# A change to a kernel

A Trainium2 kernel in raw Bass. Each change is traced through the code before it is run; then its result is given, and at the end why.

## The inputs

From the reference program:

~~~python
D_MODEL = 1024
BATCH = 1
SEQ = 2048
DEPTH = 2
DEC_BATCH = 8
DEC_SEQ = 1
PAST_LEN = 8192
PAGE_SIZE = 128
MIX_WIDTH = D_MODEL
A_HEADS = 8
A_HEAD_DIM = MIX_WIDTH // 2 // A_HEADS
A_WIDTH = A_HEADS * A_HEAD_DIM
Q_BLOCK = 128
B_GROUPS = 8
B_WIDTH = MIX_WIDTH - A_WIDTH
B_GROUP_DIM = B_WIDTH // B_GROUPS
B_CHUNK = 128
C_HEADS = 4
C_WIDTH = MIX_WIDTH
C_HEAD_DIM = C_WIDTH // C_HEADS
C_CHUNK = 128
CONV_W = 4
N_ATTN_LAYERS = (DEPTH + 1) // 2
N_MLSTM_LAYERS = DEPTH // 2
EVEN_COLS = 4 * A_WIDTH + A_HEADS + 3 * B_WIDTH
ODD_COLS = 3 * C_WIDTH + 2 * C_HEADS
EPS = 1e-6
kernel_name = "fox_gmlp_mlstm_hybrid_step"
F32 = jnp.float32
~~~

The reference program's inputs, by name, type and shape:

~~~text
x_prompt: float32 [1, 2048, 1024]
x_sample: float32 [8, 1, 1024]
cache_k: float32 [1, 640, 128, 8, 64]
cache_v: float32 [1, 640, 128, 8, 64]
cache_logf: float32 [1, 640, 128, 8]
state_c: float32 [1, 8, 4, 256, 256]
state_n: float32 [1, 8, 4, 256]
state_m: float32 [1, 8, 4]
state_conv: float32 [1, 8, 3, 1024]
page_table: int32 [8, 64]
norm_g: float32 [2, 1024]
final_g: float32 [1024]
even_w_in: float32 [1, 1024, 3592]
even_b_f: float32 [1, 8]
gmlp_ln_g: float32 [1, 512]
gmlp_ln_b: float32 [1, 512]
gmlp_w_s: float32 [1, 8, 128, 128]
gmlp_b_s: float32 [1, 8, 128]
even_w_out: float32 [1, 1024, 1024]
odd_w_in: float32 [1, 1024, 3080]
odd_b_i: float32 [1, 4]
odd_b_f: float32 [1, 4]
conv_w: float32 [1, 4, 1024]
conv_b: float32 [1, 1024]
mlstm_w_q: float32 [1, 4, 256, 256]
mlstm_w_k: float32 [1, 4, 256, 256]
mlstm_w_v: float32 [1, 4, 256, 256]
mlstm_norm_g: float32 [1, 1024]
mlstm_skip: float32 [1, 1024]
odd_w_out: float32 [1, 1024, 1024]
~~~

## The kernel

This version passes the check below. Parts that the changes do not touch are left out, as marked.

~~~python
import concourse.bass as bass
from concourse import mybir
from contextlib import ExitStack
F32 = mybir.dt.float32
BF16 = mybir.dt.bfloat16
I32 = mybir.dt.int32
ALU = mybir.AluOpType
ACT = mybir.ActivationFunctionType
AX = mybir.AxisListType
P = 128
D = 1024
KC = D // P
SEQ = 2048
NT = SEQ // P
NB = 8
PAGES = 64
N_PHYS = 640
AH, AD = 8, 64
AW = AH * AD
# ... lines 20 to 60 left out
def even_project(nc, io, keep):
    with ExitStack() as stack:
# ... lines 63 to 86 left out
        pages = s.sb("pages", [1, NB * PAGES], I32)
# ... lines 88 to 97 left out
        with ExitStack() as st2:
            s2 = Scope(nc, st2, "ep0")
            loads = s2.sems("x vec ws pages")
# ... lines 101 to 108 left out
            def _(sp):
                sp.dma_start(xs, io["x_sample"]).then_inc(loads["x"], 16)
                sp.dma_start(w_s_in[:], io["gmlp_w_s"].rearrange("g t s -> t g s")).then_inc(loads["ws"], 16)
                for k in range(KC):
                    sp.dma_start(w[:, k, :], io["even_w_in"][k * P:(k + 1) * P, :]).then_inc(w_in[k], 16)
                sp.dma_start(pages[:], io["page_table"].rearrange("(o b) p -> o (b p)", o=1)).then_inc(loads["pages"], 16)
                sp.wait_ge(loads["pages"], 16)
# ... lines 116 to 125 left out
            def _(pool):
# ... lines 127 to 130 left out
                nc.gpsimd.memset(keep["scores"][:, :, :, PAGES:PAGES + 1], NEG).then_inc(const, 1)
# ... lines 132 to 147 left out
                pool.wait_ge(loads["ws"], 16)
# ... lines 149 to 159 left out
            def _(act):
                act.dma_start(g_row[:], io["norm_g"][0, :].partition_broadcast(P)).then_inc(loads["vec"], 16)
                act.dma_start(ln_g[:], io["gmlp_ln_g"].partition_broadcast(P)).then_inc(loads["vec"], 16)
                act.dma_start(ln_b[:], io["gmlp_ln_b"].partition_broadcast(P)).then_inc(loads["vec"], 16)
                act.dma_start(b_f[:], io["even_b_f"].partition_broadcast(P)).then_inc(loads["vec"], 16)
                with nc.allow_non_contiguous_dma(reason="small vectors"):
                    act.dma_start(b_sT[:], io["gmlp_b_s"].rearrange("g t -> t g")).then_inc(loads["vec"], 16)
                    act.dma_start(w00[:], io["gmlp_w_s"][:, 0, 0].partition_broadcast(NB)).then_inc(loads["vec"], 16)
                    act.dma_start(b0[:], io["gmlp_b_s"][:, 0].partition_broadcast(NB)).then_inc(loads["vec"], 16)
# ... lines 169 to 172 left out
                act.wait_ge(loads["x"], 16)
# ... lines 174 to 189 left out
            def _(dve):
                dve.wait_ge(loads["vec"], 7 * 16)
# ... lines 192 to 243 left out
        with ExitStack() as st2:
# ... lines 245 to 254 left out
            GROUPS = 16
            USES = GROUPS // 4
            def tiles(eng, body):
                with eng.Fori(0, NT // 2 - 1) as i:
                    body(i * 2, i, 0, False)
                    body(i * 2 + 1, i, 1, False)
                body(NT - 2, NT // 2 - 1, 0, False)
                body(NT - 1, NT // 2 - 1, 1, True)
            @block.sync
            def _(sp):
# ... lines 265 to 269 left out
                sp.dma_start(x_in[0][:], io["x_prompt"][0:P, :]).then_inc(ld["x0"], 16)
                sp.dma_start(q_bc[0][:], io["q_sample"][0, :].partition_broadcast(P)).then_inc(ld["qb0"], 16)
                def body(t, pair, r, last):
                    n = 1 - r
                    if not last:
                        wait_stage(sp, st["turned"], t, back=1)
                        nxt = pair + r
                        sp.dma_start(x_in[n][:], io["x_prompt"][bass.ds((t + 1) * P, P), :]).then_inc(ld[f"x{n}"], 16)
                        wait_stage(sp, st["scored"], t, back=1)
                        sp.dma_start(q_bc[n][:], io["q_sample_flat"][bass.ds(nxt * AW, AW)].partition_broadcast(P)).then_inc(ld[f"qb{n}"], 16)
                    for g in range(GROUPS):
                        wait_stage(sp, fr[g % 4], t, per_tile=USES, nth=g // 4)
                        for j in range(2):
                            page = sp.value_load(pages[0:1, bass.ds(t * 32 + (2 * g + j), 1)], min_val=0, max_val=N_PHYS - 1)
                            sp.dma_start(kpage[g % 4][:, j, :], io["cache_k"][bass.ds(page * P, P), :]).then_inc(ld[f"kp{g % 4}"], 16)
                    wait_stage(sp, st["mixed"], t)
                    sp.dma_start(io["mix_scratch"][bass.ds(t * P, P), :], mixed[:]).then_inc(out["mixed"], 16)
                tiles(sp, body)
                wait_dma(sp, out["mixed"], NT - 1)
# ... lines 289 to 305 left out
            def _(act):
# ... lines 307 to 322 left out
                def body(t, pair, r, last):
# ... lines 324 to 338 left out
                    for n, buf, scale in (("q", q_sb, AD ** -0.5), ("k", k_sb, 1.0), ("v", v_sb, 1.0)):
# ... lines 340 to 343 left out
                        act.dma_start(io[f"{n}_prompt"][bass.ds(t * P, P), :], buf[:]).then_inc(out[n], 16)
# ... lines 345 to 347 left out
                for n in ("q", "k", "v"):
                    wait_dma(act, out[n], NT - 1)
            @block.vector
            def _(dve):
# ... lines 352 to 365 left out
                def body(t, pair, r, last):
# ... lines 367 to 373 left out
                    def total(g):
# ... lines 375 to 378 left out
                        dst = keep["scores"][:, bass.ds(pair, 1), :, first:first + 2].rearrange("p a h g -> p (a g) h")
                        op = nc.vector.tensor_reduce(dst, kpage[i][:].rearrange("p j (h d) -> p j h d", h=AH), AX.X, ALU.add)
                        op.then_inc(fr[i], 1)
                    def tile_ops():
# ... lines 383 to 389 left out
                        yield nc.vector.tensor_tensor(keep["fg"][:, bass.ds(t, 1), :].rearrange("p a h -> p (a h)"), SM[:, 0:AH], b_f[:], ALU.add).then_inc(st["fg_out"], 1)
# ... lines 391 to 419 left out
                    for g in range(GROUPS):
# ... lines 421 to 466 left out
def decode_softmax(nc, io, keep):
    HG = AH * PAGES
    with ExitStack() as st:
# ... lines 470 to 474 left out
        run_t = s.sb("run_t", [P, AH * NT])
        idx = s.sb("idx", [P, 4], I32)
        pz, sz = s.sb("pz", [P, NT * AH]), s.sb("sz", [NB, AH])
        plf, slf = s.sb("plf", [P, NT, AH]), s.sb("slf", [NB, AH])
        plf_h = s.sb("plf_h", [P, AH, NT])
        pincl = s.sb("pincl", [P, AH * NT])
# ... lines 481 to 485 left out
        loads = s.sems("idx rows")
# ... lines 487 to 497 left out
        def _(sp):
            with nc.allow_non_contiguous_dma(reason="512 page numbers"):
                sp.dma_start(idx[:], io["page_table"].rearrange("b g -> (b g)").rearrange("(i p) -> p i", p=P)).then_inc(loads["idx"], 16)
# ... lines 501 to 509 left out
            with nc.allow_non_contiguous_dma(reason="64 scores"):
                sp.dma_start(scores[0:1, :, :, PAGES], io["self_row"].rearrange("(o b) h -> o b h", o=1)).then_inc(back, 16)
            sp.wait_ge(step.sem, len(step.names))
            with nc.allow_non_contiguous_dma(reason="64 weights"):
                sp.dma_start(io["self_row"].rearrange("(o b) h -> o b h", o=1), scores[0:1, :, :, PAGES]).then_inc(stored, 16)
# ... lines 515 to 519 left out
        def _(pool):
            pool.wait_ge(loads["idx"], 16)
            for i in range(4):
                pool.indirect_dma_start(out=rows[:, i, :], out_offset=None, in_=io["cache_logf"],
                                        in_offset=bass.IndirectOffsetOnAxis(ap=idx[:, i:i + 1], axis=0)).then_inc(loads["rows"], 16)
            nc.gpsimd.memset(run[:], 1.0).then_inc(run_ready, 1)
            pool.wait_ge(run_ready, 1)
            nc.gpsimd.memset(run[:].rearrange("p (n g) -> p n g", g=PAGES)[:, :, 0:1], 0.0).then_inc(run_ready, 1)
            nc.gpsimd.memset(run_t[:], 1.0).then_inc(run_ready, 1)
            pool.wait_ge(run_ready, 3)
            nc.gpsimd.memset(run_t[:].rearrange("p (h t) -> p h t", t=NT)[:, :, 0:1], 0.0).then_inc(run_ready, 1)
        @block.scalar
        def _(act):
# ... lines 533 to 547 left out
            nc.scalar.activation(keep["negc"][:].rearrange("p t h -> p h t"), B[0][:, 0:P].rearrange("p (h t) -> p h t", t=NT), ACT.Copy, scale=-1.0).then_inc(step.sem, 1)
# ... lines 549 to 551 left out
        def _(dve):
# ... lines 553 to 561 left out
            l4 = later[:].rearrange("p b (h g) -> p (b h) g", g=PAGES)
            nc.vector.tensor_copy(total[:], l4[:, :, PAGES - 1:PAGES].rearrange("p n g -> p (n g)")).then_inc(step.sem, 1)
            step.wait(dve, "prompt_h")
            nc.vector.tensor_tensor(l4, total[:].unsqueeze(2).to_broadcast([P, NB * AH, PAGES]), l4, ALU.subtract)
# ... lines 566 to 571 left out
            for b in range(NB):
                op = nc.vector.tensor_tensor(scores[:, b, :, 0:PAGES], scores[:, b, :, 0:PAGES], B[b][:].rearrange("p (h g) -> p h g", h=AH), ALU.add)
# ... lines 574 to 582 left out
            nc.vector.tensor_tensor(flat, flat, B[2][:, 0:NB * AH].unsqueeze(2).to_broadcast([P, NB * AH, PAGES + 1]), ALU.subtract).then_inc(step.sem, 1)
# ... lines 584 to 588 left out
            nc.vector.tensor_tensor(flat, flat, total[:].unsqueeze(2).to_broadcast([P, NB * AH, PAGES + 1]), ALU.mult).then_inc(step.sem, 1)
        @block.tensor
        def _(pe):
            pe.wait_ge(loads["rows"], 64)
# ... lines 593 to 599 left out
                nc.tensor.matmul(B[b][:], keep["after"][:], lf[:, b, :], start=True, stop=False)
# ... lines 601 to 611 left out
def attend(nc, io, keep):
    with ExitStack() as st:
        s = Scope(nc, st, "at")
# ... lines 615 to 617 left out
        UN = GR * HP
        KT = s.sb("KT", [P, HP, SEQ])
        QT = [s.sb(f"QT{i}", [P, 512]) for i in range(3)]
        V = s.sb("V", [P, NT, AW])
# ... lines 622 to 626 left out
        xh = [s.sb(f"xh{i}", [P, 512]) for i in range(2)]
        vpage = [s.sb(f"vpage{i}", [P, 2, AW]) for i in range(2)]
        spage = [s.sb(f"spage{i}", [P, 2, AW]) for i in range(3)]
# ... lines 630 to 641 left out
        cres = s.sb("cres", [P, NT, 2, HP])
        mpart = s.sb("mpart", [P, 4, 2, GR])
        nm = s.sb("nm", [P, 4, 2])
        pages = s.sb("pages", [NB, PAGES], I32)
        S1 = s.ps("S1", (P, 2, 512))
        S2 = s.ps("S2", (P, 2, 512))
        O, D, Y, T = (s.ps(n) for n in "ODYT")
        const, c_const = s.sem("const"), s.sem("c_const")
        pages_in = s.sem("pages_in")
        staged = [s.sem(f"staged{i}") for i in range(3)]
        v_in = [s.sem(f"v_in{i}") for i in range(GR)]
        vp_in = [s.sem(f"vp_in{i}") for i in range(2)]
        sp_in = [s.sem(f"sp_in{i}") for i in range(3)]
        x_got = [s.sem(f"x_got{i}") for i in range(2)]
        x_put = [s.sem(f"x_put{i}") for i in range(2)]
        q_scored, maxed = s.sem("q_scored"), s.sem("maxed")
        lowered, limited = s.sem("lowered"), s.sem("limited")
        c_split = s.sem("c_split")
        k_scored, exped, used = s.sem("k_scored"), s.sem("exped"), s.sem("used")
        turned, evac = s.sem("turned"), s.sem("evac")
        o_free, inverted, gated, summed = s.sem("o_free"), s.sem("inverted"), s.sem("gated"), s.sem("summed")
        projected, h_ready = s.sem("projected"), s.sem("h_ready")
        weighed, added, paged, masked = s.sem("weighed"), s.sem("added"), s.sem("paged"), s.sem("masked")
        def count(u):
            return 4 * (u // HP + 1)
        first = [0]
        for u in range(UN):
            first.append(first[-1] + count(u))
        STEPS = first[UN]
        TAIL = 8
        unit_of = [u for u in range(UN) for _ in range(count(u))]
        def slot1(n):
            u = unit_of[n]
            qi, b = divmod(n - first[u], u // HP + 1)
            return u, qi, b, 512 if b < u // HP else (qi + 1) * P
        def slot2(i):
            u = unit_of[i]
            j = i - first[u]
            lo = P * max(0, j - 4 * (u // HP))
            return u, j, lo, 512 - lo
        p1_end = []
        for u in range(UN):
            window = count(u) - 1
            for n in range(count(u)):
                ahead = count(u + 1) if u + 1 < UN else 0
                p1_end.append(first[u + 1] + min(ahead, -(-(n + 1) * ahead // window)))
        y_at = [range(0) for _ in range(STEPS + TAIL)]
        for g in range(GR - 1):
            start, room = first[4 * (g + 1)] + 3, 2 * count(4 * (g + 1)) - 3
            for k in range(8):
                i = start + k * room // 8
                y_at[i] = range(8 * g + k, 8 * g + k + 1)
        for k in range(TAIL):
            y_at[STEPS + k] = range(8 * (GR - 1) + k, 8 * (GR - 1) + k + 1)
        turns = [("k", t, 0) for t in range(4)] + [("c", g, 0) for g in range(GR)] + [("q", u, 0) for u in range(2)] + [("m", 0, 0)]
        t_end = [len(turns)]
        def pe_us(i):
            if i >= STEPS:
                return 7.2
            p1 = p1_end[i] - (p1_end[i - 1] if i else first[1])
            return slot2(i)[3] * 3.9 / 1000 + 0.3 + 1.2 * p1 + 7.1 * len(y_at[i])
        PAIRS = NB * PAGES // 4
        GROUPS = PAIRS // 2
        SEQ_P, SEQ_G = PAIRS // NB, GROUPS // NB
        whole = sum(pe_us(i) for i in range(STEPS + TAIL - 3))
        so_far, d_end, s_end = 0.0, [], []
        closed = [STEPS + TAIL] * NB
        nd = ns = nb = 0
        for i in range(STEPS + TAIL):
            so_far += pe_us(i)
            ready = sum(i > c for c in closed)
            while nd < min(PAIRS, round(PAIRS * so_far / whole)) and nd <= SEQ_P * (ready + 1):
                nd += 1
            while ns < min(GROUPS, int(GROUPS * so_far / whole)) and ns < SEQ_G * (ready + 1):
                ns += 1
            d_end.append(nd)
            s_end.append(ns)
            if nb < NB and nd >= SEQ_P * (nb + 1) and i and s_end[i - 1] >= SEQ_G * (nb + 1):
                closed[nb] = i
                nb += 1
# ... lines 722 to 731 stand in the diff
            if i < STEPS:
                u, j = slot2(i)[:2]
                g, hp = u // HP, u % HP
                events = [("q", u + 2, 0)] if u + 2 < UN else []
                if hp == 0:
                    events = [("x", 4 * g + t, 0) for t in range(4)] + events
                elif hp < 3 and g + 1 < GR:
                    events = [("k", 4 * g + 2 + 2 * hp + t, 0) for t in range(2)] + events
                if hp >= 2:
                    events = events + [("x", 4 * g + 2 * hp - 4 + t, 1) for t in range(2)]
                here += events[j * len(events) // count(u):(j + 1) * len(events) // count(u)]
            here += [("d", b, 0) for b in range(NB) if closed[b] + 1 == i]
            turns += here
            t_end.append(len(turns))
            if i == STEPS or i and i < STEPS and i == first[unit_of[i]]:
                late[i] = [len(turns)]
                turns.append(("z", (unit_of[i] if i < STEPS else UN) - 1, 0))
                t_end[-1] = len(turns)
            if i < STEPS and i + 1 == first[unit_of[i] + 1] and unit_of[i] + 1 < UN:
                late[i].append(len(turns))
                turns.append(("m", unit_of[i] + 1, 0))
                t_end[-1] = len(turns)
        turns += [("d", b, 0) for b in range(NB) if closed[b] + 1 == STEPS + TAIL]
        TE = len(turns)
        d_turn = {a: e for e, (kind, a, _) in enumerate(turns) if kind == "d"}
        m_turn = {a: e for e, (kind, a, _) in enumerate(turns) if kind == "m"}
        z_turn = {a: e for e, (kind, a, _) in enumerate(turns) if kind == "z"}
        x_turn = {(a, h): e for e, (kind, a, h) in enumerate(turns) if kind == "x"}
        q_turn = {a: e for e, (kind, a, _) in enumerate(turns) if kind == "q"}
        k_turn = {a: e for e, (kind, a, _) in enumerate(turns) if kind == "k"}
        loads = [e for e, (kind, _, _) in enumerate(turns) if kind in "kqx"]
        load_no = {e: n for n, e in enumerate(loads)}
        def y_bank(y):
            k = y - 8 * (GR - 1)
            return (Y[:], S1[:, 0, :], S1[:, 1, :], S2[:, 0, :])[k % 4 if k > 0 else 0]
        main = st.enter_context(ExitStack())
        block = main.enter_context(nc.Block())
        @block.sync
        def _(sp):
            sp.dma_start(pages[:], io["page_table"]).then_inc(pages_in, 16)
            sp.wait_ge(pages_in, 16)
            def page(k, dst, sem):
                at = sp.value_load(pages[k // PAGES:k // PAGES + 1, k % PAGES:k % PAGES + 1], min_val=0, max_val=N_PHYS - 1)
                sp.dma_start(dst, io["cache_v"][bass.ds(at * P, P), :]).then_inc(sem, 16)
            def weighed_pair(d):
                if d >= 2:
                    sp.wait_ge(added, d - 1)
                    if (d - 2) % SEQ_P == SEQ_P - 1:
# ... lines 780 to 800 stand in the diff
            nc.gpsimd.memset(pc[:], 0.0).then_inc(c_const, 1)
            nc.gpsimd.memset(ones_bf[:], 1.0).then_inc(const, 1)
            nc.gpsimd.memset(m_qk[:], 0.0).then_inc(const, 1)
            nc.gpsimd.memset(m_kq[:], 0.0).then_inc(const, 1)
            nc.gpsimd.memset(own_head[:], 0.0).then_inc(const, 1)
            pool.wait_ge(const, 4)
            n = 4
            for strip in range(4):
                rows = slice(32 * strip, 32 * strip + 32)
                nc.gpsimd.affine_select(out=own_head[rows, :], in_=own_head[rows, :], compare_op=ALU.not_equal, fill=1.0,
                                        base=0, pattern=[[-1, AH]], channel_multiplier=1).then_inc(const, 1)
                n += 1
            pool.wait_ge(const, n)
            for hh in range(2):
                rows = slice(64 * hh, 64 * hh + 64)
                for half in range(2):
                    nc.gpsimd.affine_select(out=m_qk[rows, half, :], in_=m_qk[rows, half, :], compare_op=ALU.is_ge, fill=NEG,
                                            base=-64 * half, pattern=[[1, P]], channel_multiplier=-1).then_inc(const, 1)
                    nc.gpsimd.affine_select(out=m_kq[rows, half, :], in_=m_kq[rows, half, :], compare_op=ALU.is_ge, fill=NEG,
                                            base=64 * half, pattern=[[-1, P]], channel_multiplier=1).then_inc(const, 1)
                    n += 2
                for hp in range(HP):
                    nc.gpsimd.affine_select(out=sel[rows, hp, :], in_=ones_bf[rows, :], compare_op=ALU.is_ge, fill=0.0,
                                            base=-3 * hp, pattern=[[0, P]], channel_multiplier=1).then_inc(const, 1)
                    n += 1
            pool.wait_ge(const, n)
            for hh in range(2):
                rows = slice(64 * hh, 64 * hh + 64)
                for hp in range(HP):
                    nc.gpsimd.affine_select(out=sel[rows, hp, :], in_=sel[rows, hp, :], compare_op=ALU.is_ge, fill=0.0,
                                            base=3 * hp + 2, pattern=[[0, P]], channel_multiplier=-1).then_inc(const, 1)
            def stage_in(n):
                kind, t, half = turns[loads[n]]
                if n >= 3:
                    pool.wait_ge(turned, loads[n - 3] + 1)
                if kind == "q":
                    g, hp = t // HP, t % HP
                    pool.dma_start(stage[n % 3][:].rearrange("p (t c) -> p t c", t=4),
                                   io["q_prompt"][512 * g:512 * g + 512, P * hp:P * hp + P].rearrange("(t p) c -> p t c", p=P)).then_inc(staged[n % 3], 16)
                else:
                    source = {"k": io["k_prompt"], "x": io["mix_scratch"][:, AW * half:AW * half + AW]}[kind]
# ... lines 842 to 873 stand in the diff
                kind, a, half = turns[e]
                act.wait_ge(turned, e + 1)
                if kind == "d":
                    nc.scalar.activation(keep["s_dec"][:, 4 * a:4 * a + 4], T[:, 0:4], ACT.Copy).then_inc(evac, 1)
                elif kind == "z":
                    if a:
                        act.wait_ge(gated, a)
                    nc.scalar.activation(rc[:], T[:], ACT.Ln).then_inc(evac, 1)
                    act.wait_ge(evac, e + 1)
                    nc.scalar.activation(rc[:], rc[:], ACT.Exp, scale=-1.0).then_inc(inverted, 1)
                elif kind == "m":
                    nc.scalar.activation(mT[a % 2][:], T[:], ACT.Copy).then_inc(evac, 1)
                elif kind == "q":
                    nc.scalar.activation(QT[a % 3][:], T[:], ACT.Copy).then_inc(evac, 1)
                elif kind == "c":
                    nc.scalar.activation(cT[:, 512 * a:512 * a + 512], T[:], ACT.Copy).then_inc(evac, 1)
                else:
                    at = slice((a % 4) * P, (a % 4 + 1) * P)
                    if kind == "x" and a // 4 >= 2 - half:
                        act.wait_ge(projected, 8 * (a // 4 - 1 + half))
                    if kind == "k":
                        dst = KT[:, :, a * P:(a + 1) * P]
                    else:
                        dst = yB[:, :, at] if half else yA[(a // 4) % 2][:, :, at]
                    nc.scalar.activation(dst, T[:].rearrange("p (k n) -> p k n", k=4), ACT.Copy).then_inc(evac, 1)
            def exp(i):
                u, j, lo, n = slot2(i)
                act.wait_ge(k_scored, 2 * (i + 1))
                if i >= 2:
                    act.wait_ge(used, 2 * (i - 1))
                    act.wait_ge(summed, i - 1)
# ... lines 905 to 915 stand in the diff
                for e in range(t_end[i], t_end[i + 1]):
                    if e not in held:
# ... lines 918 to 925 stand in the diff
            c_piece = lambda n: cpc.rearrange("p t (a c) -> p t a c", a=2)[:, :, :, n:3 * HP:3]
            m_piece = lambda n: pc[:].rearrange("p t (a c) -> p t a c", a=2)[:, :, :, n]
            nc.vector.memset(D[:], 0.0).then_inc(masked, 1)
            dve.wait_ge(c_const, 2)
            nc.vector.tensor_copy(c_piece(0), by_pair(keep["negc"][:])).then_inc(c_split, 1)
            dve.wait_ge(c_split, 1)
            nc.vector.tensor_tensor(cres[:], by_pair(keep["negc"][:]), c_piece(0), ALU.subtract).then_inc(c_split, 1)
            dve.wait_ge(c_split, 2)
            nc.vector.tensor_copy(c_piece(1), cres[:]).then_inc(c_split, 1)
            dve.wait_ge(c_split, 3)
            nc.vector.tensor_tensor(cres[:], cres[:], c_piece(1), ALU.subtract).then_inc(c_split, 1)
            dve.wait_ge(c_split, 4)
            nc.vector.tensor_copy(c_piece(2), cres[:]).then_inc(c_split, 1)
            def maximum(n):
                u, qi, b, width = slot1(n)
                dve.wait_ge(q_scored, 2 * (n + 1))
                if n == first[u] and u:
                    dve.wait_ge(lowered, u)
                nc.vector.tensor_reduce(mpart[:, qi, :, b], S1[:, :, 0:width], AX.X, ALU.max).then_inc(maxed, 1)
                if n + 1 == first[u + 1]:
                    limit(u)
            def limit(u):
                g = u // HP
                dve.wait_ge(maxed, first[u + 1])
                if u:
                    dve.wait_ge(limited, 5 * u)
                nc.vector.tensor_reduce(nm[:], mpart[:, :, :, 0:g + 1], AX.X, ALU.max, negate=True).then_inc(lowered, 1)
                dve.wait_ge(lowered, u + 1)
                if u:
                    dve.wait_ge(turned, m_turn[u - 1] + 1)
                nc.vector.tensor_copy(m_piece(0), nm[:]).then_inc(limited, 1)
                dve.wait_ge(limited, 5 * u + 1)
                nc.vector.tensor_tensor(nm[:], nm[:], m_piece(0), ALU.subtract).then_inc(limited, 1)
                dve.wait_ge(limited, 5 * u + 2)
                nc.vector.tensor_copy(m_piece(1), nm[:]).then_inc(limited, 1)
                dve.wait_ge(limited, 5 * u + 3)
                nc.vector.tensor_tensor(nm[:], nm[:], m_piece(1), ALU.subtract).then_inc(limited, 1)
                dve.wait_ge(limited, 5 * u + 4)
                nc.vector.tensor_copy(m_piece(2), nm[:]).then_inc(limited, 1)
            def gate(u):
                g, hp = u // HP, u % HP
                rows = yA[g % 2][:, hp, :]
                dve.wait_ge(used, 2 * first[u + 1])
                dve.wait_ge(evac, x_turn[4 * g + 3, 0] + 1)
                nc.vector.scalar_tensor_tensor(rows, O[:], 0.5, rows, ALU.mult, ALU.mult).then_inc(o_free, 1)
            def normalise(u):
                rows = yA[(u // HP) % 2][:, u % HP, :]
                dve.wait_ge(o_free, u + 1)
                dve.wait_ge(inverted, u + 1)
                nc.vector.tensor_tensor(rows, rows, rc[:], ALU.mult).then_inc(gated, 1)
            def add_up(i):
                u, j, lo, n = slot2(i)
                dve.wait_ge(exped, 2 * (i + 1))
                if j == 0:
                    if u:
                        dve.wait_ge(turned, z_turn[u - 1] + 1)
                    nc.vector.tensor_copy(psum[:], PT[i % 2][:]).then_inc(summed, 1)
                else:
                    dve.wait_ge(summed, i)
                    nc.vector.tensor_tensor(psum[:, :, lo:512], psum[:, :, lo:512], PT[i % 2][:, :, 0:n], ALU.add).then_inc(summed, 1)
            def page_pair(d):
                b, p = d // SEQ_P, 4 * (d % SEQ_P)
                w = keep["scores"][:, b, :, p:p + 2].rearrange("p h j -> p j h").unsqueeze(3).to_broadcast([P, 2, AH, AD])
                split = lambda ap: ap.rearrange("p j (h d) -> p j h d", h=AH)
                here = vpage[d % 2][:]
                dve.wait_ge(vp_in[d % 2], 32 * (d // 2 + 1))
                if d % SEQ_P == 0:
                    if b:
                        dve.wait_ge(added, d)
                    nc.vector.tensor_tensor(split(acc[:]), split(here), w, ALU.mult).then_inc(added, 1)
                else:
                    nc.vector.tensor_tensor(split(here), split(here), w, ALU.mult).then_inc(weighed, 1)
                    dve.wait_ge(weighed, d - b)
                    dve.wait_ge(added, d)
                    nc.vector.tensor_tensor(here if d % SEQ_P == SEQ_P - 1 else acc[:], acc[:], here, ALU.add).then_inc(added, 1)
            def pick_heads(b):
                dve.wait_ge(paged, 4 * SEQ_G * (b + 1))
                if b == 0:
                    dve.wait_ge(const, 4 + 4 + 8 + 16)
                else:
# ... lines 1006 to 1008 left out
            def residual(y):
                dve.wait_ge(projected, y + 1)
                dve.wait_ge(x_got[y % 2], 16 * (y // 2 + 1))
                nc.vector.tensor_tensor(xh[y % 2][:], xh[y % 2][:], y_bank(y), ALU.add).then_inc(h_ready, 1)
            for n in range(first[1]):
                maximum(n)
            for i in range(STEPS + TAIL):
                todo = list(range(p1_end[i - 1] if i else first[1], p1_end[i])) if i < STEPS else []
                for n in todo[:1]:
                    maximum(n)
                if 1 <= i <= STEPS:
                    add_up(i - 1)
                if 1 < i < STEPS and i - 1 == first[unit_of[i - 1]]:
                    normalise(unit_of[i - 1] - 1)
                for d in in_step(d_end, i):
# ... lines 1024 to 1027 left out
                if i == STEPS or i and i < STEPS and i == first[unit_of[i]]:
                    gate((unit_of[i] if i < STEPS else UN) - 1)
                if i == STEPS:
# ... lines 1031 to 1033 left out
                for y in y_at[i]:
                    residual(y)
        @block.tensor
        def _(pe):
            halves = (slice(0, 64), slice(64, 128))
            def turn(e):
                kind, a, half = turns[e]
                if e:
                    pe.wait_ge(evac, e)
                if kind == "d":
# ... lines 1044 to 1050 left out
                elif kind == "z":
# ... lines 1052 to 1054 left out
                elif kind == "m":
# ... lines 1056 to 1058 left out
                elif kind == "c":
# ... lines 1060 to 1123 left out
            def strips(g):
# ... lines 1125 to 1127 left out
                for r in range(2):
                    n = 2 * g + r
                    pe.wait_ge(sp_in[n % 3], 32 * (n // 3 + 1))
                for strip in range(4):
                    n, j = 2 * g + strip // 2, strip % 2
                    p = (4 * n + 2 + j) % PAGES
                    op = nc.tensor.matmul(D[32 * strip:32 * strip + AH, :], keep["scores"][:, b, :, p], spage[n % 3][:, j, :],
                                          start=g % SEQ_G == 0, stop=g % SEQ_G == SEQ_G - 1, skip_group_check=True)
                    op.then_inc(paged, 1)
            def project(y):
# ... lines 1138 to 1141 left out
                if y % 8 == 0:
                    pe.wait_ge(gated, HP * (g + 1))
                    pe.wait_ge(evac, x_turn[4 * g + 3, 1] + 1)
                    if g == GR - 1:
                        pe.wait_ge(exped, 2 * STEPS)
                        pe.wait_ge(maxed, STEPS)
                need = y if y <= 8 * (GR - 1) else max(8 * (GR - 1) + 1, y - 3)
                if need:
                    pe.wait_ge(h_ready, need)
# ... lines 1151 to 1153 left out
            for e in range(t_end[0] - 1):
# ... lines 1155 to 1157 left out
            turn(t_end[0] - 1)
            for i in range(STEPS):
# ... lines 1160 to 1163 left out
                for e in range(t_end[i], t_end[i + 1]):
                    if e not in late[i]:
                        turn(e)
                for y in y_at[i]:
                    project(y)
                for g in in_step(s_end, i):
# ... lines 1170 to 1176 left out
            product(STEPS - 1)
            for i in range(STEPS, STEPS + TAIL):
                for e in range(t_end[i], t_end[i + 1]):
                    turn(e)
                for g in in_step(s_end, i):
                    strips(g)
                for y in y_at[i]:
                    project(y)
            for e in range(t_end[STEPS + TAIL], TE):
# ... lines 1186 to 1235 left out
def mlstm(nc, io, keep):
    with ExitStack() as st:
# ... lines 1238 to 1250 left out
        with ExitStack() as st2:
# ... lines 1252 to 1278 left out
            loads, const = s2.sem("loads"), s2.sem("const")
# ... lines 1280 to 1296 left out
            def tiles(eng, body):
                body(0, first=True)
                with eng.Fori(1, NT - 1) as t:
                    body(t)
                body(NT - 1, last=True)
# ... lines 1302 to 1305 left out
            def _(sp):
                sp.sem_inc(ld["x"], 16 * LEAD)
                sp.sem_inc(y_stored, 16 * LEAD)
                sp.dma_start(x[:], io["h1"][0:P, :]).then_inc(ld["x"], 16)
# ... lines 1310 to 1317 left out
                def body(t, first=False, last=False):
                    if not last:
                        wait_stage(sp, q["p_xT"], t)
                        sp.dma_start(x[:], io["h1"][bass.ds((t + 1) * P, P), :]).then_inc(ld["x"], 16)
                    wait_stage(sp, q["d_y"], t)
                    sp.dma_start(io["y2"][bass.ds(t * P, P), :], sz[:]).then_inc(y_stored, 16)
# ... lines 1324 to 1326 left out
                with nc.allow_non_contiguous_dma(reason="small outputs"):
                    sp.dma_start(io["n_prompt"].rearrange("o (h c p) -> p (o h) c", p=P, c=2), state[:, :, :, CD]).then_inc(last_out, 16)
                    wait_stage(sp, q["d_m"], NT - 1)
# ... lines 1330 to 1333 left out
                wait_dma(sp, y_stored, NT - 1)
            @block.gpsimd
            def _(pool):
# ... lines 1337 to 1347 left out
                pool.wait_ge(loads, 16 * 10)
# ... lines 1349 to 1363 left out
            def _(act):
                act.dma_start(g_row[:], io["norm_g"][1, :].partition_broadcast(P)).then_inc(loads, 16)
                act.dma_start(ngh[:], io["norm_c"].partition_broadcast(P)).then_inc(loads, 16)
                act.dma_start(skiph[:], io["skip"].partition_broadcast(P)).then_inc(loads, 16)
                act.dma_start(b_if[:, 0:CH], io["odd_b_i"].partition_broadcast(P)).then_inc(loads, 16)
                act.dma_start(b_if[:, CH:2 * CH], io["odd_b_f"].partition_broadcast(P)).then_inc(loads, 16)
                with nc.allow_non_contiguous_dma(reason="convolution weights by channel"):
                    act.dma_start(cb[:], io["conv_b"].rearrange("(c p) -> p c", p=P)).then_inc(loads, 16)
                    for j in range(4):
                        act.dma_start(cw[:, :, j], io["conv_w"][j, :].rearrange("(c p) -> p c", p=P)).then_inc(loads, 16)
# ... lines 1374 to 1396 left out
                act.wait_ge(loads, 16 * 10)
# ... lines 1398 to 1465 left out
            def _(dve):
                begin(dve, "msq xn d_cv0 d_cv1 d_cv2 d_cv carried d_sz d_g8 d_lf d_bb d_gg d_M d_ml d_dd d_wlh d_m d_skip d_sm d_num "
                           "d_den d_den2 d_dinv d_hc d_st d_mv d_var d_hn d_A d_B d_E d_y d_c")
                dve.wait_ge(loads, 16 * 10)
# ... lines 1470 to 1574 left out
            def _(pe):
# ... lines 1576 to 1683 left out
                wait_stage(pe, q["d_c"], NT - 1, per_tile=8)
# ... lines 1685 to 1689 left out
        with ExitStack() as st2:
# ... lines 1691 to 1726 left out
            PAIRS = [(b, h) for b in range(NB) for h in range(CH)]
            @block.sync
            def _(sp):
# ... lines 1730 to 1754 left out
                for i in range(len(PAIRS)):
# ... lines 1756 to 1758 left out
                    if old >= 0 and old + SLOTS < len(PAIRS):
                        sp.wait_ge(c_out[old % SLOTS], 16 * (old // SLOTS + 1))
                        sp.dma_start(C[old % SLOTS], state[old + SLOTS]).then_inc(c_in[old % SLOTS], 16)
                for i in range(SLOTS):
                    sp.wait_ge(c_out[i], 16 * len(PAIRS[i::SLOTS]))
# ... lines 1764 to 1782 left out
            def _(act):
# ... lines 1784 to 1813 left out
                for i, (b, h) in enumerate(PAIRS):
# ... lines 1815 to 1824 left out
            def _(dve):
# ... lines 1826 to 1876 left out
                for i, (b, h) in enumerate(PAIRS):
# ... lines 1878 to 1882 left out
                dve.wait_ge(updated, len(PAIRS))
# ... lines 1884 to 1911 left out
            def _(pe):
# ... lines 1913 to 1953 left out
                for i, (b, h) in enumerate(PAIRS):
# ... lines 1955 to 1962 left out
def finish(nc, io, keep, w, w_in):
    LAST = NT
    with ExitStack() as st:
# ... lines 1966 to 1974 left out
        loads = s.sem("loads")
        ld = s.sems("y0 y1 h0 h1")
# ... lines 1977 to 1979 left out
        def tiles(eng, body):
            with eng.Fori(0, NT // 2 - 1) as i:
                body(i * 2, i, 0)
                body(i * 2 + 1, i, 1)
            body(NT - 2, NT // 2 - 1, 0)
            body(NT - 1, NT // 2 - 1, 1)
            body(LAST, NT // 2, 0, n=NB)
# ... lines 1987 to 1990 left out
        def _(sp):
# ... lines 1992 to 1997 left out
            sp.dma_start(g_row[:], io["final_g"].partition_broadcast(P)).then_inc(loads, 16)
            def gated(t, r, n=P):
                wait_stage(sp, q["turned"], t, back=2)
                sp.dma_start(y[r][0:n, :], io["y2_sample"] if n == NB else io["y2"][bass.ds(t * P, P), :]).then_inc(ld[f"y{r}"], 16)
            def residual(t, r, n=P):
                wait_stage(sp, q["ssq"], t, back=2)
                sp.dma_start(h[r][0:n, :], io["h1_sample"] if n == NB else io["h1"][bass.ds(t * P, P), :]).then_inc(ld[f"h{r}"], 16)
            residual(0, 0)
            def body(t, pair, r, n=P):
# ... lines 2007 to 2011 left out
                dst = io["y_sample"] if n == NB else io["y_prompt"][bass.ds(t * P, P), :]
                sp.dma_start(dst, o[r][0:n, :]).then_inc(out[f"o{r}"], 16)
            tiles(sp, body)
            sp.wait_ge(out["o0"], 16 * (LEAD + NT // 2 + 1))
            sp.wait_ge(out["o1"], 16 * (LEAD + NT // 2))
# ... lines 2017 to 2042 left out
        def _(dve):
            begin(dve, "summed msq normed")
            dve.wait_ge(loads, 16)
# ... lines 2046 to 2079 left out
def build(nc, ins, outs):
    def scratch(name, shape):
        return nc.dram_tensor(f"scratch_{name}", shape, F32, kind="Internal").ap()
    io = {
        "x_prompt": ins["x_prompt"].rearrange("a s d -> (a s) d"),
        "x_sample": ins["x_sample"].rearrange("b a d -> (b a) d"),
        "cache_k": ins["cache_k"].rearrange("l n p h d -> (l n p) (h d)"),
        "cache_v": ins["cache_v"].rearrange("l n p h d -> (l n p) (h d)"),
# ... lines 2088 to 2118 left out
        "mix_scratch": scratch("mix", (SEQ, D)), "h1": scratch("h1", (SEQ, D)), "h1_sample": scratch("h1_sample", (NB, D)),
# ... lines 2120 to 2123 left out
    with ExitStack() as stack:
        g = Scope(nc, stack, "g")
        keep = {
# ... lines 2127 to 2131 left out
            "fg": g.sb("fg", [P, NT, AH]), "negc": g.sb("negc", [P, NT, AH]),
            "s_dec": g.sb("s_dec", [P, 4 * NB]), "s_fg": g.sb("s_fg", [NB, AH]), "s_self": g.sb("s_self", [NB, AH]),
        }
        with ExitStack() as layer0:
            keep["scores"] = Scope(nc, layer0, "g0").sb("scores", [P, NB, AH, PAGES + 1])
# ... lines 2137 to 2142 left out
_INS = ['x_prompt', 'x_sample', 'cache_k', 'cache_v', 'cache_logf', 'state_c', 'state_n', 'state_m', 'state_conv', 'page_table',
# ... lines 2144 to 2152 left out
def kernel(**inputs):
# ... lines 2154 to 2159 left out
    for name in _INS:
        a = _np.ascontiguousarray(inputs[name])
        arrays[f"in_{name}_dram"] = a
        ins[name] = nc.dram_tensor(f"in_{name}_dram", a.shape, _mybir.dt.from_np(a.dtype), kind="ExternalInput").ap()
    for name, shape in _OUTS:
        outs[name] = nc.dram_tensor(f"out_{name}_dram", shape, _mybir.dt.float32, kind="ExternalOutput").ap()
# ... lines 2166 to 2168 left out
~~~

## The check

Each version is built for the chip and then run in the instruction-level simulator with its race detector on. The run must end, and the outputs must be finite and agree with the reference within bounds. A version can fail by a data race, a semaphore race, a deadlock, NaN or inf, wrong values, a read of memory that it has not written, or a refusal by the build. The simulator fills memory that was never written with NaN and refuses most reads of bytes that still belong to an earlier tile. The race detector takes semaphore waits and drains, with what follows from them, as order. Queue order serves between TensorE's matmuls and transposes, except in the row-tile case below; on another engine it does not order a compute instruction's write after an earlier compute instruction's read, whatever the distance. It also counts as data races, when nothing orders them, two engines on one PSUM bank and 32-partition quadrant, reads included; two matmuls from different row tiles of one tiling mode into one bank and quadrant; and two Pool instructions in which different Q7 cores both read or both write the same 16 partitions, the cores being counted from each operand's start partition. A wait on an engine's compute instruction covers its earlier compute instructions. Most reads of SBUF or PSUM bytes last written under another tensor's name are refused, padding included.

## Change 1, to the kernel above

~~~diff
--- before.py
+++ after.py
@@ -722,10 +722,6 @@
         assert nd == PAIRS and ns == GROUPS and nb == NB and max(closed) < STEPS + TAIL
         def in_step(ends, i):
             return range(ends[i - 1] if i else 0, ends[i])
-        loads_at = [[] for _ in range(STEPS + TAIL)]
-        for i in range(STEPS + TAIL):
-            loads_at[i] += [("v", d + 2) for d in in_step(d_end, i) if d + 2 < PAIRS]
-            loads_at[i] += [("s", 2 * g + r) for g in in_step(s_end, i) for r in (3, 4) if 2 * g + r < 2 * GROUPS]
         late = [[] for _ in range(STEPS + TAIL + 1)]
         for i in range(STEPS + TAIL):
             here = []
@@ -780,21 +776,12 @@
                         sp.wait_ge(turned, d_turn[(d - 2) // SEQ_P] + 1)
                 for j in range(2):
                     page(4 * d + j, vpage[d % 2][:, j, :], vp_in[d % 2])
-            def strip_pair(n):
-                if n >= 3:
-                    sp.wait_ge(paged, 4 * ((n - 3) // 2 + 1))
-                for j in range(2):
-                    page(4 * n + 2 + j, spage[n % 3][:, j, :], sp_in[n % 3])
             for n in range(2):
                 weighed_pair(n)
-            for n in range(3):
-                strip_pair(n)
             for i in range(STEPS + TAIL):
-                for kind, n in loads_at[i]:
-                    if kind == "v":
-                        weighed_pair(n)
-                    else:
-                        strip_pair(n)
+                for n in in_step(d_end, i):
+                    if n + 2 < PAIRS:
+                        weighed_pair(n + 2)
         @block.gpsimd
         def _(pool):
             nc.gpsimd.memset(cpc, 0.0).then_inc(c_const, 1)
@@ -842,32 +829,17 @@
                     pool.dma_start(stage[n % 3][:], source[t * P:(t + 1) * P, :]).then_inc(staged[n % 3], 16)
             def values_in(g):
                 pool.dma_start(V[:, 4 * g:4 * g + 4, :], io["v_prompt"][512 * g:512 * g + 512, :].rearrange("(t p) c -> p t c", p=P)).then_inc(v_in[g], 16)
-            def residual_in(y):
-                if y >= 2:
-                    pool.wait_ge(x_put[y % 2], 16 * (y // 2))
-                pool.dma_start(xh[y % 2][:], io["x_prompt"][(y // 2) * P:(y // 2 + 1) * P, 512 * (y % 2):512 * (y % 2) + 512]).then_inc(x_got[y % 2], 16)
-            def residual_out(y):
-                pool.wait_ge(h_ready, y + 1)
-                pool.dma_start(io["h1"][(y // 2) * P:(y // 2 + 1) * P, 512 * (y % 2):512 * (y % 2) + 512], xh[y % 2][:]).then_inc(x_put[y % 2], 16)
             got = 0
             while got < len(loads) and loads[got] < t_end[0]:
                 stage_in(got)
                 got += 1
             values_in(0)
-            residual_in(0)
-            residual_in(1)
             for i in range(STEPS + TAIL):
-                while got < len(loads) and loads[got] < t_end[min(i + 2, STEPS + TAIL)]:
+                while got < len(loads) and loads[got] < t_end[min(i + 3, STEPS + TAIL)]:
                     stage_in(got)
                     got += 1
                 if i % 8 == 0 and 1 <= i // 8 < GR:
                     values_in(i // 8)
-                for y in y_at[i]:
-                    residual_out(y)
-                    if y + 2 < 2 * NT:
-                        residual_in(y + 2)
-            for r in range(2):
-                pool.wait_ge(x_put[r], 16 * NT)
         @block.scalar
         def _(act):
             def evacuate(e):
@@ -905,11 +877,41 @@
                 for hh in range(2):
                     h = 2 * (u % HP) + hh
                     nc.scalar.activation(PT[i % 2][:, hh, 0:n], S2[:, hh, 0:n], ACT.Exp, bias=keep["negc"][:, j, h:h + 1]).then_inc(exped, 1)
+            def strip_pair(n):
+                if n >= 3:
+                    act.wait_ge(paged, 4 * ((n - 3) // 2 + 1))
+                for j in range(2):
+                    k = 4 * n + 2 + j
+                    at = act.value_load(pages[k // PAGES:k // PAGES + 1, k % PAGES:k % PAGES + 1], min_val=0, max_val=N_PHYS - 1)
+                    act.dma_start(spage[n % 3][:, j, :], io["cache_v"][bass.ds(at * P, P), :]).then_inc(sp_in[n % 3], 16)
+            def residual_in(y):
+                if y >= 2:
+                    act.wait_ge(x_put[y % 2], 16 * (y // 2))
+                act.dma_start(xh[y % 2][:], io["x_prompt"][(y // 2) * P:(y // 2 + 1) * P, 512 * (y % 2):512 * (y % 2) + 512]).then_inc(x_got[y % 2], 16)
+            def residual_out(y):
+                act.wait_ge(h_ready, y + 1)
+                act.dma_start(io["h1"][(y // 2) * P:(y // 2 + 1) * P, 512 * (y % 2):512 * (y % 2) + 512], xh[y % 2][:]).then_inc(x_put[y % 2], 16)
+            def transfers(i):
+                for g in in_step(s_end, i - 1) if i else ():
+                    for n in (2 * g + 3, 2 * g + 4):
+                        if n < 2 * GROUPS:
+                            strip_pair(n)
+                for y in y_at[i - 1] if 0 < i <= STEPS else ():
+                    residual_out(y)
+                for y in y_at[i - 2] if 1 < i < STEPS + 2 else ():
+                    if y + 2 < 2 * NT:
+                        residual_in(y + 2)
+            act.wait_ge(pages_in, 16)
+            for n in range(3):
+                strip_pair(n)
+            residual_in(0)
+            residual_in(1)
             for e in range(t_end[0]):
                 evacuate(e)
             held = []
             for i in range(STEPS):
                 exp(i)
+                transfers(i)
                 for e in held:
                     evacuate(e)
                 held = late[i] if turns[t_end[i + 1] - 1][0] == "z" else []
@@ -918,8 +920,18 @@
                         evacuate(e)
             for e in held:
                 evacuate(e)
-            for e in range(t_end[STEPS], TE):
+            for i in range(STEPS, STEPS + TAIL):
+                for e in range(t_end[i], t_end[i + 1]):
+                    evacuate(e)
+                transfers(i)
+                for y in y_at[i]:
+                    residual_out(y)
+                    if y + 2 < 2 * NT:
+                        residual_in(y + 2)
+            for e in range(t_end[STEPS + TAIL], TE):
                 evacuate(e)
+            for r in range(2):
+                act.wait_ge(x_put[r], 16 * NT)
         @block.vector
         def _(dve):
             by_pair = lambda ap: ap.rearrange("p t (b a) -> p t a b", a=2)
~~~

### Trace

1. The diff, hunk by hunk.
 - `loads_at` is removed; nothing else in the diff keeps using it.
 - sync: `strip_pair` goes, and the loop keeps `weighed_pair(n + 2)` over `d_end` (`vpage`, `vp_in`).
 - gpsimd: `residual_in`, `residual_out` and the `x_put` end waits go; the staging bound becomes `t_end[min(i + 3, ...)]`.
 - scalar: gains `strip_pair` (`pages`, `spage`, `sp_in`, `paged`), the residual pair (`xh`, `x_got`, `x_put`, `h_ready`) and `transfers(i)` after `exp(i)`.
 - scalar tail: a loop over `STEPS..STEPS+TAIL-1`, then the remaining turns and the `x_put` waits.

2. Legality and first writers. `pages` is written by sync's DMA with `pages_in`, and scalar now has `act.wait_ge(pages_in, 16)` before its first `value_load`. The page DMAs are plain float copies with no cast or accumulate, which the Trainium skill's DMA page allows from ACT. The residual DMAs are plain too. `spage` and `xh` keep their names and sizes.

3. Sync: which waits left with `strip_pair`? Only `paged`, now in the scalar version. `weighed_pair` sees the same order of `d`: two at the start, then `d + 2` for each `d` below 126, 128 pairs in all. Its `added` and `turned` waits stay.

4. Strip slots. `n` uses `spage[n % 3]`. For g=0, n=3 and 4 wait for `paged` 4, after strips(0) has read strip pairs 0 and 1. For g=62, n=127 waits `4*(124//2+1)` = 252, and n=128 is dropped. Slots 0..2 are preloaded, so 0..127 are all issued. `sp_in` is counted 32 per use, and a slot is refilled only after `paged`, which follows the tensor engine's own `sp_in` wait, so increments of two uses cannot mix.

5. Does the one-step delay lose the last loads? `transfers(i)` takes groups of step i-1, with i up to STEPS+TAIL-1, so groups of the final step would be skipped. The closing of the last sequence needs `s_end[i - 1] >= SEQ_G * (nb + 1)`, and the assert demands `nb == NB` and `max(closed) < STEPS + TAIL`. Hence all groups are in by step STEPS+TAIL-2.

6. Could two groups in one step deadlock? strips(g) needs n=2g+1, which is loaded only after strips(g-1). If both fell in tensor step i, the load would be in `transfers(i+1)`, behind `exp(i+1)`. The shape lines for GR and HP are left out; the four-tile slices and NT=16 give GR=4, and 512 columns in 128-wide pairs give HP=4. Then counts are 4, 8, 12, 16, four units each, and STEPS=160. GROUPS=64, SEQ_G=8.

7. Group spacing. Column cost is 69632*0.0039 = 271.6, the fixed part 48, `p1` 156*1.2 = 187.2, projections 24*7.1 = 170.4, five tail steps 36: `whole` is about 713, so a group is due each 11.1. A full step with a projection and one first-pass step costs 2.0+0.3+1.2+7.1 = 10.6. First-pass bursts of 2 or 3 fall in steps without projections. So ordinary progress gives at most one group per step.

8. Catch-up after a sequence boundary remains. When group count 8(b+1) is reached at s, closing comes at s+1 and the next group at s+2, so two could appear at s+2 only if overshoot plus two steps reaches 22.3. Boundary 8 is due at 89.1: accumulated cost is 84.7 after step 21, 94.3 after 22, 102.2 after 23, 106.9 after 24. The excess is 17.8, one group. Boundary 24 at 267.4 falls near step 57 or 58; the following two steps leave no more than about 15. The other boundaries lie where projections are at least three steps apart or absent, or in the tail at 7.2 a step (at most 21.6). The doubling does not occur.

9. Groups in consecutive steps: strips(g) at i needs `transfers(i)`, which follows `exp(i)` and so scores(i). The scoring lines are left out. The printed code fixes their place: unit 0 spreads five events over four steps, so step 3 has two ordinary turns; the second waits for an evacuation that scalar does after `exp(3)`. Thus scores(3) precede the turns, and strips come after turns in the same loop body.

10. Residuals, by hand. For unit 4, start=19 and room=13 give projections y=0..7 at 19, 20, 22, 23, 25, 27, 28, 30. For y=0, `residual_out(0)` comes in `transfers(20)`, waiting `h_ready` 1 from vector step 19. `residual_in(2)` comes in `transfers(21)`, waiting `x_put[0]` 16. Vector needs it at step 22. For y=4 at 25 the refill is at 27 and y=6 is at 28. Before the tail, every y+2 lies three or more steps on.

11. Does scalar, blocked in `transfers(i)`, hold what vector step i-1 or tensor step i-1 needs? All evacuations of ordinary turns of step i-1 are already past. The held `z` is evacuated after `transfers(i)`, but its consumers are `normalise` at vector step i and tensor turns of step i. `gate` of step i-1 needs `used` and an old `x_turn`. An `m` turn of step i has its evacuation after `transfers(i)`, which waits only on step i-1. No cycle forms.

12. Tail. At i=160 scalar evacuates `z`, runs `transfers(160)`, then `residual_out(24)`. Tensor does turns, strips, then project(24); the strip loads from step 159 were issued before scalar's wait on `h_ready` 25. `residual_in(26)` follows at once. For i=161 turns, then loads from step 160, then y=25. The guards `0 < i <= STEPS` and `1 < i < STEPS + 2` keep steps 158 and 159 covered once and tail y uncounted twice.

13. Data order of `xh`: DMA in, `x_got`, vector add, `h_ready`, DMA out, `x_put`, DMA in. All links are semaphores, so the DMA page's warning that same-queue DMAs are unordered is met. Final waits are 16*NT=256, sixteen stores per parity, covering `h1` before the block ends.

14. gpsimd lookahead: `stage[n % 3]` is still guarded by `turned, loads[n - 3] + 1`. `values_in(1)` at i=8 now waits behind staging for turns below `t_end[11]`, so at most step 10; V rows 4..7 are first used at step 16. Groups 2 and 3 at 16 and 24 precede 48 and 96.

15. Riskiest is scalar now blocking on `paged` and `h_ready` between exponentials. It is closed by `in_step(s_end, i - 1)` and `y_at[i - 1]`, which ask only for work of the previous step. No fault is met; the forecast is a pass, with the left-out tensor lines as the remaining doubt.

Verdict before the run: it passes the check (chance of passing: 86 in 100).

### Result

The version passed the check. It also gave the right result on a Trainium2 chip.

## Why change 1 passed

A near version deadlocked:

~~~text
DeadlockException: Deadlock detected!
simulate(): machine quiescent with 6 timeline(s) still parked — deadlock:
  The program has branches, so an instruction said to be still to come may never run.
  Core 0: DVE is stuck at I-16232 (TensorTensor, kernel.py:1023): at_x_got1 (Sem117) is 240 and must be >= 256. Everything found on this core that adds to it has run; ACT I-14334 (DMACopy, kernel.py:890) is the last in program order.
[cut]
~~~

From that version to this one:

~~~diff
--- before.py
+++ after.py
@@ -897,7 +897,7 @@
                         if n < 2 * GROUPS:
                             strip_pair(n)
-                for y in y_at[i - 2] if i > 1 else ():
+                for y in y_at[i - 1] if 0 < i <= STEPS else ():
                     residual_out(y)
-                for y in y_at[i - 3] if i > 2 else ():
+                for y in y_at[i - 2] if 1 < i < STEPS + 2 else ():
                     if y + 2 < 2 * NT:
                         residual_in(y + 2)
@@ -925,9 +925,10 @@
                     evacuate(e)
                 transfers(i)
+                for y in y_at[i]:
+                    residual_out(y)
+                    if y + 2 < 2 * NT:
+                        residual_in(y + 2)
             for e in range(t_end[STEPS + TAIL], TE):
                 evacuate(e)
-            for i in (STEPS + TAIL, STEPS + TAIL + 1):
-                for y in y_at[i - 2]:
-                    residual_out(y)
             for r in range(2):
                 act.wait_ge(x_put[r], 16 * NT)
~~~

The riskiest place is the tail. There the vector engine takes one `y` per step, and `xh` has only two slots, so each tail refill must be issued within the remaining steps. With GR=4 and HP=4 (inferred; their lines are left out), y=24..31 fall on steps STEPS..STEPS+7. `residual(31)` waits for `x_got[1]` to reach 16*(31//2+1)=256.

In the near version `residual_in(y + 2)` used `y_at[i - 3]`. For y=29, at STEPS+5, that means i=STEPS+8=STEPS+TAIL. The last `transfers(i)` call is at STEPS+TAIL-1, and the two extra iterations after the loop issued only `residual_out`. So `residual_in(31)` was never issued. The odd loads y=1..29 number 15, and 15*16=240 is the value in the message, which adds that every found increment had run.

This version issues `residual_out(y)` and `residual_in(y + 2)` in the tail step itself, so y=29 loads 31 at STEPS+5. The guards `0 < i <= STEPS` and `1 < i < STEPS + 2` keep the delayed paths off tail values, so no transfer is repeated. The tail's `h_ready` wait is safe because the evacuations of that step, and the strip loads for the groups of the step before, come first. The kernel before the change issued both transfers in step i for every `y`. The rule comes from the code and the message: each awaited increment must actually be issued.

The trace in hindsight. The forecast was right. Step 12 decided it: the tail's `residual_in(26)` "follows at once", and the guards exclude tail values from the delayed path. It stopped at 26 and did not run the case the near version lost, y=29 loading 31. Step 13's sixteen stores per parity agree with the code but do not trace that load.

Steps 7 and 8 recount to within 0.1: 69632 columns, about 713 in all, 106.8 after step 24, where the trace has 106.9. Step 14 puts the first use of V rows 4..7 at step 16, where unit 4 starts; by `slot2` the key tile `j` reaches 4 only at step 20, so the margin is larger than stated. Steps 158 and 159 in step 12 hold no `y`; the last projection inside the loop is at step 124. Steps 6 to 8 rest on inferred GR and HP, and step 9 infers left-out scoring lines; the pass is consistent with them. Step 11's doubt about scalar blocking is settled for this run.

To carry over. When loads are moved to another engine and delayed by some loop steps, run the last few indices: check that the delayed issue for the final load still falls inside the loop, or that the tail code issues it, and that no index is covered twice.
